# A change to a kernel

A Trainium2 kernel in raw Bass. Each change is traced through the code before it is run; then its result is given, and at the end why.

## The inputs

From the reference program:

~~~python
D_MODEL = 1024
BATCH = 1
SEQ = 512
DEPTH = 1
HEAD_DIM = 64
SB_WIDTH = D_MODEL // 2
N_HEADS_SB = SB_WIDTH // HEAD_DIM
DSA_WIDTH = D_MODEL // 2
N_HEADS_DSA = DSA_WIDTH // HEAD_DIM
KV_DIM = HEAD_DIM
IDX_HEADS = 8
IDX_DIM = 64
INDEX_TOPK_MAX = 256
BLOCK_Q = 128
REL_BUCKETS = 32
REL_MAX_DIST = 128
N_EXPERTS = 16
N_GROUPS = 4
EXPERTS_PER_GROUP = N_EXPERTS // N_GROUPS
TOP_K = 2
D_EXPERT = D_MODEL // 2
N_MOD = 6
EPS = 1e-6
IN_SIZES = [SB_WIDTH, SB_WIDTH, SB_WIDTH,
            DSA_WIDTH, KV_DIM, KV_DIM,
            IDX_HEADS * IDX_DIM, IDX_DIM, IDX_HEADS,
            D_MODEL, D_MODEL]
N_IN = int(sum(IN_SIZES))
IN_OFFSETS = [int(o) for o in np.cumsum(IN_SIZES)[:-1]]
kernel_name = "hybrid_stickbreak_dsa_grouped_moe_adaln"
_drawn_inputs = setup_inputs
def setup_inputs(seed: int = 0) -> dict:
    key = jax.random.key(seed)
    ks = jax.random.split(key, 20)
    f32 = jnp.float32
    nrm = lambda k, shape, s: jax.random.normal(k, shape, f32) * s
    return {
        "x": nrm(ks[0], (BATCH, SEQ, D_MODEL), 1.0),
        "c": nrm(ks[1], (BATCH, D_MODEL), 1.0),
        "w_ada": nrm(ks[2], (DEPTH, D_MODEL, N_MOD * D_MODEL), 0.5 * D_MODEL ** -0.5),
        "b_ada": nrm(ks[3], (DEPTH, N_MOD * D_MODEL), 0.02),
        "norm1_g": 1.0 + nrm(ks[4], (DEPTH, D_MODEL), 0.02),
        "w_in": nrm(ks[5], (DEPTH, D_MODEL, N_IN), D_MODEL ** -0.5),
        "q_norm_g": 1.0 + nrm(ks[6], (DEPTH, HEAD_DIM), 0.02),
        "k_norm_g": 1.0 + nrm(ks[7], (DEPTH, KV_DIM), 0.02),
        "rel_bias": nrm(ks[8], (REL_BUCKETS, N_HEADS_DSA), 0.5),
        "w_o_a": nrm(ks[9], (DEPTH, SB_WIDTH, D_MODEL), SB_WIDTH ** -0.5),
        "w_o_b": nrm(ks[10], (DEPTH, DSA_WIDTH, D_MODEL), DSA_WIDTH ** -0.5),
        "w_out": nrm(ks[11], (DEPTH, D_MODEL, D_MODEL), D_MODEL ** -0.5),
        "norm2_g": 1.0 + nrm(ks[12], (DEPTH, D_MODEL), 0.02),
        "router_w": nrm(ks[13], (D_MODEL, N_EXPERTS), D_MODEL ** -0.5),
        "router_b": nrm(ks[14], (N_EXPERTS,), 0.01),
        "w_gate": nrm(ks[15], (DEPTH, N_EXPERTS, D_MODEL, D_EXPERT), D_MODEL ** -0.5),
        "w_up": nrm(ks[16], (DEPTH, N_EXPERTS, D_MODEL, D_EXPERT), D_MODEL ** -0.5),
        "w_down": nrm(ks[17], (DEPTH, N_EXPERTS, D_EXPERT, D_MODEL), D_EXPERT ** -0.5),
    }
def setup_inputs(seed=0):
    import zlib
    import numpy as np
    out = dict(_drawn_inputs(seed))
    spreads = {}
    factors = {'norm1_g': 5.329,
     'q_norm_g': 8.0,
     'k_norm_g': 8.0,
     'rel_bias': 3.441,
     'norm2_g': 3.106,
     'router_b': 3.045}
    for name, (base, spread) in spreads.items():
        noise = np.random.default_rng([zlib.crc32(name.encode()), seed]).standard_normal(out[name].shape)
        drawn = base * np.exp(spread * noise) if base else spread * noise
        out[name] = __import__('jax').numpy.asarray(drawn.astype(out[name].dtype))
    for name, factor in factors.items():
        out[name] = (out[name] * factor).astype(out[name].dtype)
    return out
~~~

## The kernel

This version passes the check below. Parts that the changes do not touch are left out, as marked.

~~~python
from contextlib import ExitStack
import numpy as np
import concourse.bass as bass
from concourse import mybir
F32 = mybir.dt.float32
F32R = mybir.dt.float32r
BF16 = mybir.dt.bfloat16
I32 = mybir.dt.int32
ALU = mybir.AluOpType
ACT = mybir.ActivationFunctionType
AX = mybir.AxisListType
P = 128
D = 1024
S = 512
KD = D // P
NT = S // P
DH = 64
HEADS = 8
HW = HEADS * DH
# ... lines 20 to 28 left out
SCALE = DH ** -0.5
# ... lines 30 to 36 left out
C_QI = C_KVB + 2 * DH
C_KI = C_QI + HW
C_WI = C_KI + DH
C_GA = C_WI + HEADS
KVW = 2 * DH + HEADS
# ... lines 42 to 56 left out
def hybrid_layer(nc, x, c, w_ada, b_ada, norm1_g, w_in, q_norm_g, k_norm_g, rel_bias, w_o_a, w_o_b,
# ... lines 58 to 74 left out
    qkn = at("qkn", [NT, 10, DH], F32, 112)
# ... lines 76 to 85 left out
    kiT = at("kiT", [S], F32, 168)
    kbT = at("kbT", [S], F32, 170)
    vwT = at("vwT", [S], F32, 170)
# ... lines 89 to 99 left out
    qk_sq = at("qk_sq", [NT, 10, DH], F32, 152)
# ... lines 101 to 146 left out
    ident = tiny("ident", [P])
# ... lines 148 to 152 left out
    before = tiny("before", [P])
# ... lines 154 to 167 left out
    qkg = tiny("qkg", [2 * DH])
# ... lines 169 to 182 left out
    with ExitStack() as ctx:
# ... lines 184 to 201 left out
        PARTS = [(0,), (1,), (2, 3), (4, 5), (6, 7)]
        C_V = 2 * DH
        VW = DH + HEADS
        C_Q = C_V + VW
# ... lines 206 to 208 left out
        def add_mq(ks):
            nk = len(ks)
            rows = w_in[0][P * ks[0]:P * ks[0] + P * nk].rearrange("(k p) n -> p k n", p=P)
            add_w("mq", [(0, DH, rows[:, :, C_KI:C_KI + DH]),
                         (DH, C_V + DH, rows[:, :, C_KVB:C_KVB + 2 * DH]),
                         (C_V + DH, C_Q, rows[:, :, C_WI:C_WI + HEADS]),
# ... lines 215 to 221 left out
        for ks in PARTS:
# ... lines 223 to 226 left out
        add_in("qa", C_QA)
        add_in("ka", C_KA)
# ... lines 229 to 248 left out
        N_RAW = len(chunks)
# ... lines 250 to 277 left out
        st_bias, st_mod, st_out = sem("st_bias"), sem("st_mod"), sem("st_out")
# ... lines 279 to 283 left out
        bias_ps, bias_sb = sem("bias_ps"), sem("bias_sb")
        seg_ready = sem("seg_ready")
        kvT_sb, kv_ps, ld_ki = sem("kvT_sb"), sem("kv_turned"), sem("ld_ki_copy")
        evac = [sem("evac_low"), sem("evac_high")]
# ... lines 288 to 290 left out
        mod1_ps, mod1_sb, h_full, xT_dve = (sem(n) for n in ("mod1_ps", "mod1_sb", "h_full", "xT_by_dve"))
# ... lines 292 to 321 left out
        SEGS = [("misc", 1, None), ("qb", 0, False), ("qa", 1, True), ("ada1", 0, None),
                ("ka", 1, True), ("ada2", 1, None), ("qi", 0, True), ("va", 1, False)]
# ... lines 324 to 327 left out
        def seg_done(name, m):
            return 4 * seg_at[name] + m + 1
        def half_before(name):
            half = SEGS[seg_at[name]][1]
            return 4 * sum(1 for _, h, _ in SEGS[:seg_at[name]] if h == half)
        def bank(name, m):
            return ps[4 * SEGS[seg_at[name]][1] + m]
        used, n_used = [], 0
        for n, ch in enumerate(chunks):
# ... lines 337 to 341 left out
            elif n == first[name][-1]:
                used.append((seg_ready, seg_done("qb" if name == "mq" else name, 3)))
# ... lines 344 to 363 left out
        def _(sp):
# ... lines 365 to 385 left out
            def stage_loads(X, e, b, first_):
                z0 = 0 if first_ else 10 - 6 * b
                for cc in range(4 if first_ else 6):
# ... lines 389 to 398 left out
                    elif z < 10:
                        sp.wait_ge(seg_ready, seg_done("wo1", 3))
# ... lines 401 to 429 left out
        def _(pool):
# ... lines 431 to 438 left out
            link(pool.memset(ident[:, :], 0.0))
            tri(ident, 1.0, ALU.not_equal, 0, 1, -1)
# ... lines 441 to 461 left out
            pool.dma_start(qkg[:, 0:DH], q_norm_g.partition_broadcast(P).rearrange("p a d -> p (a d)")).then_inc(ld_small, 16)
            pool.dma_start(qkg[:, DH:2 * DH], k_norm_g.partition_broadcast(P).rearrange("p a d -> p (a d)")).then_inc(ld_small, 16)
# ... lines 464 to 470 left out
            pool.dma_start(bias_d, bv_sb[0:HEADS, :]).then_inc(st_bias, 16)
            pool.wait_ge(kv_ps, 1)
            pool.dma_start(kiT[DH:2 * DH, :], kiT[0:DH, :]).then_inc(ld_ki, 16)
# ... lines 474 to 476 left out
            pool.wait_ge(evac[0], half_before("ada1") + 4)
            pool.dma_start(mod_d[0], modrow[0:1, :]).then_inc(st_mod, 16)
            pool.wait_ge(evac[1], half_before("ada2") + 4)
            pool.dma_start(mod_d[1], modrow[0:1, :]).then_inc(st_mod, 16)
            for i in range(1, NT):
# ... lines 482 to 485 left out
                if i == 2:
                    pool.wait_ge(st_bias, 16)
# ... lines 488 to 501 left out
            pool.wait_ge(seg_ready, seg_done("ob1", 3))
# ... lines 503 to 516 left out
                pool.indirect_dma_start(out[0], bass.IndirectOffsetOnAxis(slot_tok[:, X % N_EXP:X % N_EXP + 1], 0),
                                        (ys_last if X % N_EXP == N_EXP - 1 else ys)[:, :], None, compute_op=ALU.add).then_inc(scat, 16)
            def fetch(X):
                pool.wait_ge(idx_ok, X + 1)
                if X >= 2:
                    pool.wait_ge(hg_ps, 2 * X - 2)
                pool.indirect_dma_start(gx[X % 2][:, :], None, rows_d,
                                        bass.IndirectOffsetOnAxis(slot_tok[:, X % N_EXP:X % N_EXP + 1], 0)
                                        ).then_inc(rows_in[X % 2], 16)
            def expert_pass(X0):
                if X0:
                    pool.wait_ge(scat, 16 * X0)
                fetch(X0)
                if X0 == 0:
                    pool.memset(fetch_mark[:, :], 0.0).then_inc(fetch_begun, 1)
                fetch(X0 + 1)
                for X in range(X0, X0 + N_EXP, 2):
                    if X > X0:
                        scatter(X - 2)
                    if X + 2 < X0 + N_EXP:
                        fetch(X + 2)
                        fetch(X + 3)
                    if X > X0:
                        scatter(X - 1)
                scatter(X0 + N_EXP - 2)
                scatter(X0 + N_EXP - 1)
            pool.wait_ge(st_rows, 16 * NT)
            expert_pass(0)
            pool.wait_ge(route_ok, 1)
            more = pool.value_load(over[0:1, 0:1], min_val=0, max_val=1)
            with pool.If(more > 0):
                for p in range(1, PASSES):
                    expert_pass(p * N_EXP)
                pool.nop()
        @block.tensor
        def _(pe):
            def split_ready(n):
                pe.wait_ge(chunk_split, n + 1)
            def three(o, a, b, start, stop):
                pe.matmul(o, a[0], b[1], start=start, stop=False)
                pe.matmul(o, a[1], b[0], start=False, stop=False)
                return pe.matmul(o, a[0], b[0], start=False, stop=stop)
            def wpart(w, k, n0, n1):
                s_ = spl_slot[w]
# ... lines 561 to 567 stand in the diff
                    split_ready(n)
# ... lines 569 to 574 stand in the diff
                            xs = slice(0, S) if stationary else slice(P * m, P * m + P)
                            xx = tuple(part[:, kk, xs] for part in X)
                            if stationary:
                                last = three(bank(name, m)[:, :], wpart(w_of[n], k, P * m, P * m + P), xx, go, end)
                            else:
                                last = three(bank(name, m)[:, :], xx, wpart(w_of[n], k, 0, 512), go, end)
                        if ci == len(raws) - 1:
                            last.then_inc(seg_ready, 1)
                        elif m == 3:
                            last.then_inc(w_used, 1)
            def ada_seg(part):
                name = f"ada{part}"
                if half_before(name):
                    pe.wait_ge(evac[SEGS[seg_at[name]][1]], half_before(name))
                pe.wait_ge(chunk_split, first[name][-1] + 1)
                for m in range(4):
                    pe.matmul(bank(name, m)[:, :], ones[:, :], acc[part % 2][:, 512 * m:512 * m + 512],
                              start=True, stop=True).then_inc(seg_ready, 1)
            pe.wait_ge(early_ok, 1)
            def x_turned(tt, k, dst):
                return pe.transpose(ps[dst][:, P * tt:P * tt + P], xres[:, tt, P * k:P * k + P], ident[:, :])
            pe.wait_ge(ld_bg, 32)
            pe.matmul(ps[7][:, 256:256 + 3 * KD], bgrow[0:3 * KD, :], ident[0:3 * KD, 0:3 * KD], start=True, stop=True
                      ).then_inc(bg_ps, 1)
            def mod1_sums(u):
                split_ready(mod1_last[u])
                for j in range(2 * len(PARTS[u])):
                    last = pe.matmul(mod1_at(u, j, j + 1), accm[u % 2][:, P * j:P * j + P], ones[:, 0:1],
                                     start=True, stop=True)
                last.then_inc(mod1_ps, 1)
            H = (act_hi, act_lo)
            def keep_clock(n, o, cols):
# ... lines 607 to 612 stand in the diff
                if u in (1, 2):
                    keep_clock(5, ps[6][:, 3 * P:4 * P].rearrange("p (c s) -> p c s", c=1), 1)
                ks = PARTS[u]
                n = first["mq"][u]
                w = w_of[n]
                s_ = spl_slot[w]
                wide = CH // len(ks)
                split_ready(n)
                final = u == len(PARTS) - 1
                def wp(i, n0, n1):
                    return w_hi[s_][:, wide * i + n0:wide * i + n1], w_lo[s_][:, wide * i + n0:wide * i + n1]
                for i, kk in enumerate(ks):
                    pe.wait_ge(hT_sp, kk + 1)
                    if kk == 0:
                        pe.wait_ge(xT_dve, 1)
                    last = three(bank("misc", 0)[:, :], wp(i, 0, C_V), tuple(x_[:, kk, :] for x_ in H), kk == 0, kk == KD - 1)
                if u == 0:
                    for tt in range(NT):
                        turned = x_turned(tt, KD - 1, 0)
                    turned.then_inc(xT_ps, 1)
                    pe.wait_ge(xT_dve, 2)
                if final:
                    last.then_inc(seg_ready, 1)
                for i, kk in enumerate(ks):
                    last = three(bank("misc", 1)[0:VW, :], wp(i, C_V, C_Q), tuple(x_[:, kk, :] for x_ in H), kk == 0, kk == KD - 1)
                if final:
                    last.then_inc(seg_ready, 3)
# ... lines 640 to 647 stand in the diff
                                  ).then_inc(bias_ps, 1)
                    if m == 3 and final:
                        pe.wait_ge(bias_sb, 1)
                        pe.matmul(ps[7][0:HEADS, 0:BIAS_LEN - 512], rel_sb[0:BUCKETS, :], oh_sb[0:BUCKETS, 512:BIAS_LEN],
                                  start=True, stop=True).then_inc(bias_ps, 1)
                    for i, kk in enumerate(ks):
                        last = three(bank("qb", m)[:, :], tuple(x_[:, kk, P * m:P * m + P] for x_ in H),
                                     wp(i, C_Q, MQW), kk == 0, kk == KD - 1)
                    if final:
                        last.then_inc(seg_ready, 1)
                if not final:
                    last.then_inc(w_used, 1)
            pe.wait_ge(bg_sb, 1)
            mod1_sums(0)
            for tt in range(NT):
                pe.wait_ge(h_rows, tt + 1)
                for k in range(KD - 1):
                    last = x_turned(tt, k, k)
# ... lines 666 to 685 stand in the diff
                return t[o:o + DH, h // 2, c0:c1]
            def z(m):
                hp, i = STEPS[m]
                if m >= 2:
                    pe.wait_ge(a_ready, m - 1)
                for r in range(2):
                    last = pe.matmul(zt[m % 2][:, r, 0:S - P * i], head(kaT, 2 * hp + r, P * i, P * i + P),
                                     head(qaT, 2 * hp + r, P * i, S), start=True, stop=False, skip_group_check=True)
                last.then_inc(z_ps, 1)
            def z_ahead():
                pe.wait_ge(evac[0], half_before("oa0"))
                z(0)
                z(1)
            seg("va", H, z_ahead)
            def suffix(m):
                hp, i = STEPS[m]
                pe.wait_ge(sp_ready, m + 1)
                for r in range(2):
                    pe.matmul(zt[m % 2][:, r, 0:S - P * i], negtri[:, :], sp_tile(hp, i)[:, r, :], start=False, stop=False,
                              skip_group_check=True)
                if NT - 1 - i >= 2:
                    pe.wait_ge(sp_sum, 2 * hp + NT - 2 - i)
                for r in range(2):
                    if i < NT - 1:
                        pe.matmul(zt[m % 2][:, r, P:S - P * i], negones[:, :], sp_tile(hp, i + 1)[:, r, :],
                                  start=False, stop=False, skip_group_check=True)
                    last = pe.matmul(zt[m % 2][:, r, 0:P], identb[:, :], neg_ge[:, :], start=False, stop=True,
                                     skip_group_check=True)
                last.then_inc(s_ps, 1)
            def av_a(hp):
                pe.wait_ge(a_ready, NT * (hp + 1))
                if hp:
                    pe.wait_ge(oa_sp, hp)
                for i in range(NT):
                    for r in range(2):
                        o = DH * r
                        a = P * hp + o
                        last = pe.matmul(ps[4][o:o + DH, P * i:S], va[:, i, a:a + DH], ab[i][:, r, :], start=(i == 0),
                                         stop=(i == NT - 1), skip_group_check=True)
                last.then_inc(oa_ps, 1)
            n_side = [0]
            def side_task(kind, a, hp):
                n = n_side[0]
                n_side[0] += 1
                if n:
                    pe.wait_ge(side_sb, n)
                if kind == "idx":
                    if n == 0:
                        pe.wait_ge(ld_ki, 16)
                    for r in range(2):
                        last = pe.matmul(sd[:, r, 0:P * (a + 1)], head(qiT, 2 * hp + r, P * a, P * a + P),
                                         kiT[DH * r:DH * r + DH, 0:P * (a + 1)], start=True, stop=True,
                                         skip_group_check=True)
                else:
                    pe.wait_ge(qk_norm, 1)
                    for q in range(2 if a < 2 else 1):
                        t = 2 * a + q
                        for tt in range(NT):
                            last = pe.transpose(sd[:, q, P * tt:P * tt + P],
                                                qkn[:, tt, 2 * t:2 * t + 2].rearrange("p h d -> p (h d)"), ident[:, :])
# ... lines 746 to 763 left out
            for m, (hp, i) in enumerate(STEPS):
# ... lines 765 to 776 left out
                if m == 0:
                    pe.wait_ge(evac[1], half_before("ob0"))
            AVB = {2 * n + 2: (n // 2, n % 2) for n in range(2 * NT)}
            def logits(p):
# ... lines 781 to 784 left out
                for r in range(2):
                    pe.matmul(zt[p % 2][:, r, 0:n], head(qbT, 2 * hp + r, P * i, P * i + P),
                              kbT[DH * r:DH * r + DH, 0:n], start=True, stop=False, skip_group_check=True)
# ... lines 788 to 793 left out
            def turn(p):
                i, hp = UNITS[p]
                pe.wait_ge(p_norm, p + 1)
                for r in range(2):
                    if p:
                        pe.wait_ge(pT_sb, 2 * (p - 1) + r + 1)
                    for b in range(i + 1):
                        last = pe.transpose(ps[4 + r][:, P * b:P * b + P], lrow[p % 2][:, r, P * b:P * b + P], ident[:, :])
                    last.then_inc(pT_ps, 1)
            def av_b(i, g):
# ... lines 804 to 807 left out
                for b in range(i + 1):
                    for r in range(2):
                        o = DH * r
                        heads = pT[n % 2][:, b, :].rearrange("p (e r s) -> p e r s", e=2, r=2)[:, :, r, :]
                        last = pe.matmul(ps[6][o:o + DH, 0:2 * P].rearrange("p (e s) -> p e s", e=2),
                                         vb[:, b, o:o + DH], heads, start=(b == 0), stop=(b == i), skip_group_check=True)
# ... lines 814 to 833 left out
            seg("oa0", oaT)
# ... lines 835 to 837 left out
            seg("ob0", obT)
            seg("oa1", oaT)
            seg("ob1", obT)
# ... lines 841 to 843 left out
            seg("wo0", H, merged_all)
            n_turned = [0]
            def turn_x1(half, tt):
# ... lines 847 to 851 left out
                for k in range(4):
                    a = 512 * half + P * k
                    last = pe.transpose(ps[n % 3][:, P * k:P * k + P], xres[:, tt, a:a + P], ident[:, :])
# ... lines 855 to 878 left out
            pe.wait_ge(evac[1], half_before("wo1"))
            def out_cols(m, ci, k0, k1):
                split_ready(wo1[ci])
                for k in range(k0, k1):
                    kk = 4 * ci + k
                    last = three(bank("wo1", m)[:, :], tuple(x_[:, kk, P * m:P * m + P] for x_ in H),
                                 wpart(w_of[wo1[ci]], k, 0, 512), kk == 0, kk == KD - 1)
                if k1 == 4:
                    if ci:
                        last.then_inc(seg_ready, 1)
# ... lines 889 to 923 left out
            def turn_rows(X, b):
# ... lines 925 to 927 left out
                for u in range(2):
                    for j in range(4):
                        kk = 4 * u + j
                        last = pe.transpose(ps[2 + u][:, P * j:P * j + P], gx[b][:, P * kk:P * kk + P], ident[:, :])
# ... lines 932 to 1000 left out
            def turn_hid(X):
                pe.wait_ge(hid_ok, X + 1)
                for f in range(4):
                    t = pe.transpose(ps[4][:, P * f:P * f + P], silu[:, P * f:P * f + P], ident[:, :])
# ... lines 1005 to 1053 left out
        def _(act):
# ... lines 1055 to 1058 left out
                act.wait_ge(act_chain, n_chain[0])
            def high(n):
                w = w_of[n]
                act.wait_ge(raw_in[raw_slot[n]], fill[n])
                if spl_prev[w] is not None:
                    act.wait_ge(*used[spl_prev[w]])
                nk = chunks[n][1]
                top = max(b for _, b, _ in chunks[n][2])
                act.activation(cols(w_hi[spl_slot[w]], 0, top, nk), cols(raw[raw_slot[n]], 0, top, nk), ACT.Copy
                               ).then_inc(hi_ready, 1)
            act.wait_ge(ld_c, 16)
            act.activation(sc_col[:, :], c_col[:, :], ACT.Silu).then_inc(sc_ready, 1)
            act.preload_act_table_set("sqrt_and_others")
            act.wait_ge(early_ok, 1)
            for tt in range(NT):
                act.wait_ge(ld_x[tt], 16)
                act.activation(junk1[tt % 2][:, :], xres[:, tt, :], ACT.Square, accum_out=st[:, tt, 0:1]).then_inc(h_ss, 1)
                act.wait_ge(h_ss, tt + 1)
                act.activation(st[:, tt, 1:2], st[:, tt, 0:1], ACT.Sqrt, bias=epsc[:, 0:1], scale=1.0 / D).then_inc(h_sd, 1)
            raws = [n for n in range(N_RAW) if n in w_of]
            todo = iter(raws)
            def x_copy(k, src):
                act.activation(xT[:, k, :], ps[src][:, :], ACT.Copy).then_inc(xT_sb, 1)
            def h_high(u):
                act.wait_ge(mod1_sb, u + 1)
                for k in PARTS[u]:
                    src = xT[:, k, :] if k else ps[0][:, :]
                    if k:
                        act.wait_ge(xT_sb, 4)
                        act.wait_ge(xT_dve, 3)
                    act.activation(hfull[:, k % 4, :], src, ACT.Identity, bias=mod1[:, 0, k:k + 1],
                                   scale=mod1[:, 1, k:k + 1]).then_inc(h_full, 1)
                    act.wait_ge(h_full, k + 1)
                    act.activation(act_hi[:, k, :], hfull[:, k % 4, :], ACT.Copy).then_inc(hT_hi, 1)
            high(next(todo))
            act.wait_ge(xT_ps, 1)
            h_high(0)
            for k in (1, 2, 3):
                x_copy(k, k)
            act.wait_ge(xT_ps, 2)
            x_copy(KD - 1, 0)
            high(next(todo))
            h_high(1)
            for u in range(2, len(PARTS)):
# ... lines 1103 to 1109 stand in the diff
                    act.wait_ge(seg_ready, seg_done(name, m))
                    act.activation(dst[:, m, :], bank(name, m)[:, :], ACT.Copy, scale=scale).then_inc(evac[half], 1)
            def mod_rows(part):
                name = f"ada{part}"
                if part == 2:
                    act.wait_ge(st_mod, 16)
                for m in range(4):
# ... lines 1117 to 1151 stand in the diff
            n_side = [0]
            def side_task(kind, a, hp):
                n = n_side[0]
                n_side[0] += 1
                act.wait_ge(side_ps, n + 1)
                if kind == "idx":
                    k = HP * (a - 1) + hp
                    if k:
                        act.wait_ge(score_ok, 2 * k)
                    act.activation(rel[:, :, 0:P * (a + 1)], sd[:, :, 0:P * (a + 1)], ACT.Relu).then_inc(side_sb, 1)
                elif a < 2:
                    act.activation(qbT[:, 2 * a:2 * a + 2, :], sd[:, :, :], ACT.Copy, scale=SCALE).then_inc(side_sb, 1)
                else:
                    act.activation(kbT[:, :], sd[:, 0, :], ACT.Copy).then_inc(side_sb, 1)
            def soft(m):
                hp, i = STEPS[m]
                t = sp_tile(hp, i)[:, :, :]
                act.wait_ge(z_ps, m + 1)
                free = NT * (hp - 1) if i >= 2 else NT * hp
                if free > 0:
                    act.wait_ge(s_ps, free)
                link(act.activation(t, zt[m % 2][:, :, 0:S - P * i], ACT.Abs))
                link(act.activation(t, t, ACT.Exp, scale=-1.0))
                act.activation(t, t, ACT.Ln, bias=1.0).then_inc(z_soft, 1)
            def weights(m):
                hp, i = STEPS[m]
                act.wait_ge(s_ps, m + 1)
                if hp:
                    act.wait_ge(oa_ps, hp)
                act.activation(ab[i][:, :, :], zt[m % 2][:, :, 0:S - P * i], ACT.Exp).then_inc(a_ready, 1)
            def oa_high(hp):
                act.wait_ge(oa_ps, hp + 1)
                act.activation(oaT[0][:, hp, :], ps[4][:, :], ACT.Copy).then_inc(oa_hi, 1)
            n_gate = [0]
            def gate_rows(triples):
                while n_gate[0] < min(triples // 8, 16):
                    b = n_gate[0]
                    n_gate[0] += 1
                    act.wait_ge(gate_ps, b + 1)
                    g = g_a if b < KD else g_b
                    act.activation(g[:, b % KD, :], ps[7][:, :], ACT.Copy).then_inc(gate_sb, 1)
                    if b % 2:
                        high(next(todo))
            soft(0)
            soft(1)
            high(next(todo))
# ... lines 1198 to 1221 left out
            def pT_copy(p):
# ... lines 1223 to 1226 left out
                for r in range(2):
                    h = 2 * hp + r
                    act.wait_ge(pT_ps, 2 * p + r + 1)
                    act.activation(pT[n % 2][:, 0:i + 1, P * (h % 4):P * (h % 4) + P],
                                   ps[4 + r][:, 0:P * (i + 1)].rearrange("p (b s) -> p b s", b=i + 1), ACT.Copy
                                   ).then_inc(pT_sb, 1)
            def ob_high(n):
                i, g = n // 2, n % 2
                act.wait_ge(ob_ps, n + 1)
                act.activation(obT[0][:, 2 * g:2 * g + 2, P * i:P * i + P],
                               ps[6][:, 0:2 * P].rearrange("p (e s) -> p e s", e=2), ACT.Copy).then_inc(ob_hi, 1)
# ... lines 1238 to 1255 left out
            assert next(todo) == first["oa1"][0] + 0
            high(first["oa1"][0])
            high(next(todo))
            def merge_high(k):
                act.wait_ge(merged_ok, k + 1)
                act.wait_ge(gate_ps, 16)
                act.activation(act_hi[:, k, :], g_a[:, k, :], ACT.Copy).then_inc(m_hi, 1)
            for k in range(KD // 2):
                merge_high(k)
            high(next(todo))
            for k in range(KD // 2, KD):
                merge_high(k)
            for nxt in todo:
                high(nxt)
# ... lines 1270 to 1281 left out
            def x1_copy(half, tt):
# ... lines 1283 to 1287 left out
                act.activation(dst, ps[n % 3][:, :].rearrange("p (k s) -> p k s", k=4), ACT.Copy).then_inc(x1T_act, 1)
            def high_e(z, zi, turn):
# ... lines 1290 to 1299 left out
                act.activation(e_hi[s_][:, :], e_raw[r][:, :], ACT.Copy).then_inc(e_top, 1)
# ... lines 1301 to 1319 left out
            def hg_high(X, b):
                for u in range(2):
                    act.wait_ge(hg_ps, 2 * X + u + 1)
                    act.activation(hgT_hi[:, b, 4 * u:4 * u + 4, :], ps[2 + u][:, :].rearrange("p (k s) -> p k s", k=4),
                                   ACT.Copy).then_inc(hg_hi, 1)
            def stage(X, Y, b, first_, last_):
# ... lines 1326 to 1342 left out
                if last_:
                    act.activation(hidT_hi[:, 0:2, :], ps[4][:, 0:2 * P].rearrange("p (k s) -> p k s", k=2), ACT.Copy
# ... lines 1345 to 1347 left out
                    act.activation(hidT_hi[:, 2:4, :], ps[4][:, 2 * P:4 * P].rearrange("p (k s) -> p k s", k=2), ACT.Copy
                                   ).then_inc(hidT_h2, 1)
                    return
                act.activation(hidT_hi[:, :, :], ps[4][:, :].rearrange("p (k s) -> p k s", k=4), ACT.Copy
# ... lines 1352 to 1372 left out
        @block.vector
        def _(dve):
            n_chain = [0]
            def link(ins):
                n_chain[0] += 1
                ins.then_inc(dve_chain, 1)
                dve.wait_ge(dve_chain, n_chain[0])
            def low(n):
                w = w_of[n]
                dve.wait_ge(hi_ready, w + 1)
                top = max(b for _, b, _ in chunks[n][2])
                s_ = spl_slot[w]
                hi, lo, r = (cols(t, 0, top, chunks[n][1]) for t in (w_hi[s_], w_lo[s_], raw[raw_slot[n]]))
                dve.tensor_tensor(lo, r, hi.bitcast(F32), ALU.subtract).then_inc(chunk_split, 1)
            def ada_step(n):
                part, k = int(chunks[n][0][3]), n_ada[0] % KD
                n_ada[0] += 1
                if k == 0:
                    dve.wait_ge(ld_bada[part], 16)
                dve.wait_ge(raw_in[raw_slot[n]], fill[n])
                a = acc[part % 2][:, :]
                dve.scalar_tensor_tensor(out=a, in0=raw[raw_slot[n]][:, :], scalar=sc_col[:, k:k + 1], in1=a,
                                         op0=ALU.mult, op1=ALU.add).then_inc(chunk_split, 1)
                dve.wait_ge(chunk_split, n + 1)
            n_ada = [0]
            todo = iter(range(N_RAW))
            def raw_chunks(count):
                for _ in range(count):
                    n = next(todo, None)
                    if n is not None:
                        low(n) if n in w_of else ada_step(n)
            def x_scaled(tt):
                dve.wait_ge(h_sd, tt + 1)
                link(dve.reciprocal(st[:, tt, 1:2], st[:, tt, 1:2]))
                dve.tensor_scalar(xres[:, tt, :], xres[:, tt, :], st[:, tt, 1:2], None, ALU.mult).then_inc(h_rows, 1)
            def x_copy(k):
                dve.wait_ge(xT_ps, 1)
                dve.tensor_copy(xT[:, k, :], ps[k][:, :]).then_inc(xT_dve, 1)
            def mod1_cols(u):
                ks = PARTS[u]
                dve.wait_ge(mod1_ps, u + 1)
                for i, k in enumerate(ks):
                    dve.scalar_tensor_tensor(out=mod1[:, 1, k:k + 1], in0=mod1_at(u, i, i + 1), scalar=bg[:, 1, k:k + 1],
                                             in1=bg[:, 2, k:k + 1], op0=ALU.add, op1=ALU.mult)
# ... lines 1417 to 1424 stand in the diff
            def mod1_step(u, k0, k1):
                n_ = KD // len(PARTS[u])
                width = 2 * P * len(PARTS[u])
                a = accm[u % 2][:, 0:width]
                for k in range(k0, k1):
                    if k % n_ == 0:
                        n = mod1_at_work[0] = next(todo)
                        dve.wait_ge(raw_in[raw_slot[n]], fill[n])
                    n = mod1_at_work[0]
                    q = k % n_
                    w_ = raw[raw_slot[n]][:, width * q:width * q + width]
                    if k == 0:
                        last = dve.tensor_scalar(a, w_, sc_col[:, 0:1], None, ALU.mult)
                    else:
                        last = dve.scalar_tensor_tensor(out=a, in0=w_, scalar=sc_col[:, k:k + 1], in1=a, op0=ALU.mult,
                                                        op1=ALU.add)
                    if q == n_ - 1:
                        last.then_inc(chunk_split, 1)
                        dve.wait_ge(chunk_split, n + 1)
                    else:
                        link(last)
            mod1_at_work = [0]
            dve.wait_ge(sc_ready, 1)
            mod1_step(0, 0, 6)
            dve.wait_ge(bg_ps, 1)
            dve.tensor_copy(bg[:, :, :].rearrange("p a k -> p (a k)"), ps[7][:, 256:256 + 3 * KD]).then_inc(bg_sb, 1)
            dve.wait_ge(bg_sb, 1)
            link(dve.tensor_scalar(bg[:, 1, :], bg[:, 1, :], 1.0, None, ALU.add))
            mod1_step(0, 6, KD)
            x_scaled(0)
            x_scaled(1)
            mod1_cols(0)
            x_scaled(2)
            x_scaled(3)
            raw_chunks(1)
            x_copy(4)
            x_copy(5)
            h_low(0)
            x_copy(6)
            mod1_step(1, 0, KD)
            raw_chunks(1)
            mod1_cols(1)
            mod1_step(2, 0, 2)
# ... lines 1468 to 1478 stand in the diff
                dve.wait_ge(bias_ps, r + 1)
                dve.tensor_copy(bv_sb[0:HEADS, 512 * r:512 * r + n_], ps[7][0:HEADS, 0:n_]).then_inc(bias_sb, 1)
            raw_chunks(first["va"][0] - N_EARLY - 1)
            dve.wait_ge(evac[0], half_before("ada1"))
            dve.wait_ge(evac[1], half_before("qa"))
            qv = qkn[:, :, :, :].rearrange("p t h d -> p (t h d)")
            link(dve.tensor_tensor(qk_sq[:, :, :, :].rearrange("p t h d -> p (t h d)"), qv, qv, ALU.mult))
            dve.tensor_reduce(st[:, :, :], qk_sq[:, :, :, :], AX.X, ALU.add).then_inc(qk_var, 1)
            dve.wait_ge(qk_sd, 1)
            link(dve.reciprocal(st[:, :, :], st[:, :, :]))
            for tt in range(NT):
                link(dve.tensor_tensor(qkn[:, tt], qkn[:, tt], st[:, tt, :].unsqueeze(2).broadcast_to([P, 10, DH]), ALU.mult))
            dve.wait_ge(ld_small, 64)
            for tt in range(NT):
                dve.tensor_tensor(qkn[:, tt, 0:8], qkn[:, tt, 0:8],
                                  qkg[:, 0:DH].unsqueeze(1).broadcast_to([P, 8, DH]), ALU.mult)
                last = dve.tensor_tensor(qkn[:, tt, 8:10], qkn[:, tt, 8:10],
                                         qkg[:, DH:2 * DH].unsqueeze(1).broadcast_to([P, 2, DH]), ALU.mult)
            last.then_inc(qk_norm, 1)
            raw_chunks(3)
            def softplus(m):
                hp, i = STEPS[m]
                t = sp_tile(hp, i)
                dve.wait_ge(z_soft, m + 1)
                link(dve.scalar_tensor_tensor(out=t[:, :, :], in0=zt[m % 2][:, :, 0:S - P * i], scalar=0.0, in1=t[:, :, :],
                                              op0=ALU.max, op1=ALU.add))
                dve.tensor_tensor(t[:, :, 0:P], t[:, :, 0:P], before[:, :].unsqueeze(1).broadcast_to([P, 2, P]), ALU.mult
                                  ).then_inc(sp_ready, 1)
            def sums(m):
                hp, i = STEPS[m]
                if i not in (1, 2):
                    return
                dve.wait_ge(s_ps, m + 1)
                t = sp_tile(hp, i)
                dve.tensor_tensor(t[:, :, P:], t[:, :, P:], sp_tile(hp, i + 1)[:, :, :], ALU.add).then_inc(sp_sum, 1)
            def oa_low(hp):
                dve.wait_ge(oa_hi, hp + 1)
                dve.tensor_tensor(oaT[1][:, hp, :], ps[4][:, :], oaT[0][:, hp, :].bitcast(F32), ALU.subtract
                                  ).then_inc(oa_sp, 1)
            n_side, rounds = [0], []
            def side_task(kind, a, hp):
                n = n_side[0]
                n_side[0] += 1
# ... lines 1522 to 1552 left out
            def gate_splits(triples):
                while n_gate[0] < min(triples // 8, 16):
                    b = n_gate[0]
                    n_gate[0] += 1
                    if b % 2:
                        raw_chunks(1)
            softplus(0)
            for m, (hp, i) in enumerate(STEPS):
                if m + 1 < len(STEPS):
                    softplus(m + 1)
                if m == 0:
                    raw_chunks(1)
# ... lines 1565 to 1621 left out
            def gated(name):
                half, k = int(name[2]), {"a": 0, "b": 1}[name[1]]
                dve.wait_ge(gate_sig, 2 * half + k + 1)
                for m in range(4):
                    j = 4 * half + m
                    dve.wait_ge(seg_ready, seg_done(name, m))
                    t = (g_a, g_b)[k][:, j, :]
                    dve.tensor_tensor(t, bank(name, m)[:, :], t, ALU.mult).then_inc(evac[k], 1)
                    if k:
                        dve.wait_ge(evac[1], half_before(name) + m + 1)
# ... lines 1632 to 1637 left out
            raw_chunks(1)
            gated("ob0")
            raw_chunks(1)
# ... lines 1641 to 1643 left out
            raw_chunks(1)
# ... lines 1645 to 1647 left out
            def residual(half, m):
                name = f"wo{half}"
                dve.wait_ge(seg_ready, seg_done(name, m))
                t = etmp[m % 2][:, :]
                a = slice(512 * half, 512 * half + 512)
                dve.tensor_tensor(t, bank(name, m)[:, :], gate1[:, a], ALU.mult).then_inc(evac[half], 1)
                dve.wait_ge(evac[half], half_before(name) + m + 1)
# ... lines 1655 to 1689 left out
            raw_chunks(2)
# ... lines 1691 to 1694 left out
            raw_chunks(1)
# ... lines 1696 to 1912 left out
~~~

## The check

Each version is built for the chip and then run in the instruction-level simulator with its race detector on. The run must end, and the outputs must be finite and agree with the reference within bounds. A version can fail by a data race, a semaphore race, a deadlock, NaN or inf, wrong values, a read of memory that it has not written, or a refusal by the build. The simulator fills memory that was never written with NaN and refuses most reads of bytes that still belong to an earlier tile.

## Change 1, to the kernel above

~~~diff
--- before.py
+++ after.py
@@ -561,7 +561,8 @@
                 return (w_hi[s_][:, 512 * k + n0:512 * k + n1], w_lo[s_][:, 512 * k + n0:512 * k + n1])
             def seg(name, X, between=None):
                 stationary = SEGS[seg_at[name]][2]
-                if half_before(name):
+                by_bank = name in ("qa", "ka")
+                if half_before(name) and not by_bank:
                     pe.wait_ge(evac[SEGS[seg_at[name]][1]], half_before(name))
                 raws = first[name]
                 for ci, n in enumerate(raws):
@@ -569,6 +570,10 @@
                     if ci and between:
                         between()
                     for m in range(4):
+                        if ci == 0 and name == "qa" and m == 1:
+                            pe.wait_ge(evac[1], half_before("qa"))
+                        if ci == 0 and name == "ka":
+                            pe.wait_ge(evac[1], half_before("ka") - 3 + m)
                         for k in range(4):
                             kk = 4 * ci + k
                             go, end = ci == 0 and k == 0, ci == len(raws) - 1 and k == 3
@@ -607,6 +612,18 @@
                 for _ in range(n):
                     pe.matmul(o, ident[:, :], iota[:, :].unsqueeze(1).broadcast_to([P, cols, P]), start=False, stop=False,
                               skip_group_check=True)
+            def kv_turned():
+                pe.wait_ge(xT_dve, 3)
+                pe.wait_ge(kvT_sb, 1)
+                for tt in range(NT):
+                    last = pe.transpose(bank("misc", 2)[:, DH * tt:DH * tt + DH], kiT[DH:2 * DH, P * tt:P * tt + P],
+                                        ident[DH:2 * DH, DH:2 * DH])
+                last.then_inc(kv_ps, 1)
+                pe.wait_ge(kvT_sb, 2)
+                for tt in range(NT):
+                    last = pe.transpose(bank("misc", 1)[:, VW * tt:VW * tt + VW], vwT[0:VW, P * tt:P * tt + P],
+                                        ident[0:VW, 0:VW])
+                last.then_inc(kv_ps, 1)
             def mq_part(u):
                 if u == 1:
                     pe.wait_ge(const_ready, 2)
@@ -640,8 +657,10 @@
                 if u == 0:
                     pe.wait_ge(xT_sb, 4)
                 for m in range(4):
-                    if m == 2 and not final:
+                    if m == (2 if u < 2 else 1) and not final:
                         mod1_sums(u + 1)
+                    if m == 3 and final:
+                        kv_turned()
                     if m == 1 and final:
                         pe.wait_ge(ld_rel, 32)
                         pe.matmul(ps[7][0:HEADS, 0:512], rel_sb[0:BUCKETS, :], oh_sb[0:BUCKETS, 0:512], start=True, stop=True
@@ -666,20 +685,9 @@
             last.then_inc(xT_ps, 1)
             for u in range(len(PARTS)):
                 mq_part(u)
-            pe.wait_ge(xT_dve, 3)
-            pe.wait_ge(kvT_sb, 1)
-            for tt in range(NT):
-                last = pe.transpose(bank("misc", 2)[:, DH * tt:DH * tt + DH], kiT[DH:2 * DH, P * tt:P * tt + P],
-                                    ident[DH:2 * DH, DH:2 * DH])
-            last.then_inc(kv_ps, 1)
-            pe.wait_ge(kvT_sb, 2)
-            for tt in range(NT):
-                last = pe.transpose(bank("misc", 0)[:, VW * tt:VW * tt + VW], vwT[0:VW, P * tt:P * tt + P], ident[0:VW, 0:VW])
-            last.then_inc(kv_ps, 1)
             pe.wait_ge(bias_sb, 2)
             seg("qa", H)
-            ada_seg(1)
-            seg("ka", H)
+            seg("ka", H, lambda: ada_seg(1))
             seg("qi", H, lambda: ada_seg(2))
             def head(t, h, c0, c1):
                 o = DH * (h % 2)
@@ -1103,7 +1111,6 @@
                 high(next(todo))
                 h_high(u)
             high(next(todo))
-            high(next(todo))
             def seg_copy(name, dst, scale=1.0):
                 half = SEGS[seg_at[name]][1]
                 for m in range(4):
@@ -1117,35 +1124,40 @@
                     act.wait_ge(seg_ready, seg_done(name, m))
                     act.activation(modrow[0:1, 512 * m:512 * m + 512], bank(name, m)[0:1, :], ACT.Copy
                                    ).then_inc(evac[SEGS[seg_at[name]][1]], 1)
+            def qb_copy(m):
+                act.wait_ge(seg_ready, seg_done("qb", m))
+                act.activation(qkn[:, m, 0:8, :].rearrange("p h d -> p (h d)"), bank("qb", m)[:, :], ACT.Copy
+                               ).then_inc(evac[0], 1)
             act.wait_ge(seg_ready, seg_done("misc", 0))
             act.activation(kiT[:, :], bank("misc", 0)[:, :], ACT.Copy).then_inc(kvT_sb, 1)
             act.wait_ge(seg_ready, seg_done("misc", 3))
             act.activation(vwT[0:VW, :], bank("misc", 1)[0:VW, :], ACT.Copy).then_inc(kvT_sb, 1)
-            for m in range(4):
-                act.wait_ge(seg_ready, seg_done("qb", m))
-                act.activation(qkn[:, m, 0:8, :].rearrange("p h d -> p (h d)"), bank("qb", m)[:, :], ACT.Copy
-                               ).then_inc(evac[0], 1)
+            qb_copy(0)
+            qb_copy(1)
+            high(next(todo))
             act.wait_ge(kv_ps, 2)
-            vw = bank("misc", 0)[:, 0:NT * VW].rearrange("p (t n) -> p t n", t=NT)
+            vw = bank("misc", 1)[:, 0:NT * VW].rearrange("p (t n) -> p t n", t=NT)
             for c_ in range(2):
                 act.activation(vb[:, :, DH * c_:DH * c_ + DH], vw[:, :, 0:DH], ACT.Copy)
             act.activation(wi[:, :, :], vw[:, :, DH:VW], ACT.Copy).then_inc(evac[1], 2)
             kr = bank("misc", 2)[:, 0:NT * DH].rearrange("p (t n) -> p t n", t=NT)
             act.activation(qkn[:, :, 8, :], kr, ACT.Copy)
             act.activation(qkn[:, :, 9, :], kr, ACT.Copy).then_inc(evac[1], 2)
+            qb_copy(2)
+            qb_copy(3)
             high(next(todo))
             act.wait_ge(st_bias, 16)
-            high(next(todo))
             seg_copy("qa", qaT, SCALE)
             high(next(todo))
             mod_rows(1)
             high(next(todo))
             seg_copy("ka", kaT)
             high(next(todo))
-            mod_rows(2)
             high(next(todo))
             act.wait_ge(qk_var, 1)
             act.activation(st[:, :, :], st[:, :, :], ACT.Sqrt, bias=epsc[:, 0:1], scale=1.0 / DH).then_inc(qk_sd, 1)
+            mod_rows(2)
+            high(next(todo))
             seg_copy("qi", qiT)
             high(next(todo))
             act.preload_act_table_set("natural_log_exp_and_others")
@@ -1417,8 +1429,10 @@
                 a, b = ks[0], ks[-1] + 1
                 dve.tensor_tensor(mod1[:, 0, a:b], mod1_at(u, len(ks), 2 * len(ks)), bg[:, 0, a:b], ALU.add
                                   ).then_inc(mod1_sb, 1)
-            def h_low(u):
+            def h_low(u, between=None):
                 for k in PARTS[u]:
+                    if between and k != PARTS[u][0]:
+                        between()
                     dve.wait_ge(hT_hi, k + 1)
                     dve.tensor_tensor(act_lo[:, k, :], hfull[:, k % 4, :], act_hi[:, k, :].bitcast(F32), ALU.subtract
                                       ).then_inc(hT_sp, 1)
@@ -1468,11 +1482,14 @@
             h_low(1)
             mod1_step(2, 2, KD)
             for u in range(2, len(PARTS)):
+                raw_chunks(1)
                 mod1_cols(u)
-                raw_chunks(1)
-                h_low(u)
                 if u + 1 < len(PARTS):
-                    mod1_step(u + 1, 0, KD)
+                    mod1_step(u + 1, 0, 2)
+                    h_low(u, lambda: mod1_step(u + 1, 2, 3))
+                    mod1_step(u + 1, 3, KD)
+                else:
+                    h_low(u)
             raw_chunks(1)
             for r in range(2):
                 n_ = (512, BIAS_LEN - 512)[r]
~~~

### Trace

1. Hunks in order.
- `seg`: the opening `evac[1]` wait is dropped for `qa` and `ka`; per-bank waits are added in the `m` loop (ps[4..7]).
- New `kv_turned()`: transposes into misc 2 (ps[6]) and misc 1 (ps[5]; formerly misc 0, ps[4]).
- `mq_part`: `mod1_sums(u + 1)` moves to m == 1 for u >= 2; `kv_turned()` is called at m == 3 of the last part.
- PE main line: the inline transposes are gone; `ada_seg(1)` runs inside `ka`.
- ACT: one `high` moves later, `qb_copy` is split around the kv copies, `vw` reads ps[5], other `high` calls shift, and `mod_rows(2)` goes after the sqrt.
- DVE: `h_low` gains `between`; `raw_chunks(1)` precedes `mod1_cols`; `mod1_step` is split 0..2, 2..3, 3..8.

2. Numbers. From SEGS, seg_ready reaches 4 for misc, 5..8 for qb, 9..12 for qa, 13..16 for ada1, 17..20 for ka, 21..24 for ada2, 25..28 for qi. `half_before`: qa = 4, ada1 = 4, ka = 8, ada2 = 12, qi = 8, va = 16.

3. Can `qa` m=0 overwrite ps[4] while it is read? It has no evac wait. The ps[4] reader is the kiT copy, `then_inc(kvT_sb, 1)`, and `kv_turned` on PE does `pe.wait_ge(kvT_sb, 1)` before qa. The second reader, `vw`, now reads `bank("misc", 1)`, ps[5]. So ps[4] is free. At m=1 PE waits `evac[1] >= 4`; ACT gives +2 after wi (vb and wi read ps[5]) and +2 after the two kr copies (ps[6]), so m=1, 2 and 3 are covered. ps[7] was used by bias: `pe.wait_ge(bias_sb, 2)` precedes qa. Closed.

4. `ka` waits `8 - 3 + m`: 5, 6, 7, 8. `seg_copy("qa")` raises evac[1] to 5 after ps[4], 6 after ps[5], 7, then 8 after ps[7]. Only ACT increments it at this stage, on a strict FIFO queue. Each bank is drained before its overwrite, and ACT reading ps[5] beside PE writing ps[4] uses different banks. The ci=1 trip needs no further wait.

5. Does `kv_turned` touch a busy bank? ps[6]: the x_copy(6) read is covered by `xT_dve >= 3`, which stays. ps[5]: the misc-1 group ended with seg_ready +3; ACT copied vwT and raised kvT_sb to 2, awaited before the transposes. Width is 4*72 = 288 of 512 columns. The unseen `mod1_at` bank was last written by mod1_sums(4) in part 3; the final part's `hT_sp` waits for k = 6, 7 pass through h_high(4), hence mod1_sb 5, so DVE has finished reading it. kiT's upper half is rewritten by Pool only after kv_ps 1.

6. Is there a cycle at the final part? PE at m == 3 needs kvT_sb 2 and bias_sb 1. ACT order: high(mq4), h_high(4), high(qa0), kiT, vwT, qb_copy(0), qb_copy(1), high(qa1), then kv_ps. kvT_sb needs seg_ready 4 only, given before the qb matmuls. high(qa0) waits on an earlier mq part. If high(qa1) reuses mq4's slot it waits seg_ready 8; PE reaches 8 without anything later from ACT. bias_sb 1 needs DVE past `raw_chunks(1)`, that is low(qa0), whose high is already issued; bias_ps 1 came at m == 1. No cycle.

7. Are vb, wi and qkn written too early? kv_ps 2 can now arrive before qb m=3 and before the second bias matmul read their operands. Addresses of vb, wi and oh_sb are left out, as is the number of split slots. With two slots, high(qa1) waits for seg_ready 8 first and orders those writes after both. qkn was already being written by qb_copy(0) while PE ran later m, and act_hi/act_lo stay live into qa, so they cannot share these outputs. No printed line shows an overlap.

8. High counts. Old, from qa0 to the natural_log preload: nine calls. New: qa0, qa1, ka0, [qa copy], ka1, [mod_rows 1], qi0, [ka copy], qi1, va0, [sqrt], [mod_rows 2], va1, [qi copy], next: nine. Iterator order is unchanged.

9. Deadlock around ka and ada1? PE: ka ci=0, split_ready(ka1), ada_seg(1), ka ci=1. high(ka0) precedes the qa copy and needs at most qa0 used; qa0 needs evac[1] 4, already raised. high(ka1) needs at most seg_ready 12 and precedes mod_rows(1), which waits 13..16. So ka1 is split before ACT blocks on ada1. ada_seg(1) waits evac[0] 4, reached by qb_copy(3), which comes before high(ka0). seg_ready still rises ada1 then ka. high(qi0) needs at most ka ci=0.

10. Deadlock around the sqrt? ACT waits qk_var before mod_rows(2). DVE must split everything before va, qi1 included; high(qi0) and high(qi1) precede the wait, and ada steps need only loads and acc. high(va0), with two slots, waits for qi ci=0, which PE runs before ada_seg(2) once evac[0] is 8, given by mod_rows(1). DVE's evac[0] 4 and evac[1] 4 are earlier. PE's ada_seg(2) needs evac[1] 12, from the ka copy. va waits 16, raised by mod_rows(2). Pool's wait for 16 holds likewise. Closed.

11. DVE loop. u=2: low(mq2), cols(2), step(3, 0, 2), h_low k=2, step k=2, h_low k=3, step 3..8. Chunk order stays mq then mod1: n_ = 4, a chunk is taken at k=0 and k=4, and `mod1_at_work` carries it over the split. PARTS 2..4 each hold two k, so `between` runs exactly once; the lambda reads u in its own iteration. u=4 takes the else branch. low(mq_u) before cols(u) needs high(mq_u), which ACT issues before h_high(u); its slot waits for part u-2 at most, whose mod1_sums(u-1) input DVE has finished. accm: step(u+1) overwrites the half read by mod1_sums(u-1); mod1_cols(u) waited mod1_ps u+1, which follows it. hfull: cols(4) comes after h_low(2), guarding rows 2 and 3. Each link still follows its accumulate.

12. mod1_sums at m == 1 for u = 2, 3: it waits split of mod1_last[u+1], which DVE produces from ACT and loads without PE's later m. The keep_clock trips, u = 1 and 2, see the same sums as before.

13. Forecast: no fault follows from the printed lines. The riskiest new access is qa m=0 into ps[4] without an evac wait, closed by `pe.wait_ge(kvT_sb, 1)` and the vw move to ps[5]. The residual doubt is the hidden placement of vb, wi and oh_sb, and the slot counts.

Verdict before the run: it passes the check (chance of passing: 83 in 100).

### Result

The version passed the check. It also gave the right result on a Trainium2 chip.

## Why change 1 passed

A near version failed with a data race:

~~~text
RaceCondition: Single-core race (core 0)
WRITE(qaT_73) without proper synchronization with prior op READ(bv_sb_88) that updates st_bias to 16, but this WRITE only waited on st_bias >= 0. The prior op is SDMA packets on SWDGE queue 0 (qPoolDynamic) engines 0,1,2,3,4,5,6,7 (#10 on engine 0).
Prior Instruction I-755 :  PL DMACopy wait:S[bias_sb]>=2 out=[dt.float32@bias_scratch_set:[[640, 8], [1, 640]]] in=[dt.float32@bv_sb_88_set:[[640, 8], [1, 640]]] queue=qPoolDynamic mode=Copy oob_is_err=True cce_op=AluOpType.bypass single_packet=False ant_dge_precooked=False  update:S[st_bias]+=16
[cut]
~~~

From that version to this one:

~~~diff
--- before.py
+++ after.py
@@ -1147,6 +1147,6 @@
             qb_copy(3)
             high(next(todo))
+            act.wait_ge(st_bias, 16)
             seg_copy("qa", qaT, SCALE)
-            act.wait_ge(st_bias, 16)
             high(next(todo))
             mod_rows(1)
~~~

The easiest place to break is ACT's first write of `qaT`. Pool's `pool.dma_start(bias_d, bv_sb[0:HEADS, :]).then_inc(st_bias, 16)` reads `bv_sb`, and the message sets the `qaT` write against that read, so the two share bytes (their `at` lines are not printed). The change removes the `high(next(todo))` after `act.wait_ge(st_bias, 16)` but leaves the wait ahead of `seg_copy("qa", qaT, SCALE)`.

In the near version the wait stood after the copy. The message says exactly that: the WRITE to `qaT_73` "only waited on st_bias >= 0" while I-755 reads `bv_sb_88`. PE's `pe.wait_ge(bias_sb, 2)` before `qa` cannot replace it: I-755 itself waits `S[bias_sb]>=2`, so that value shows the DMA may start, not that it has read. The DMA page of the Trainium skill gives the deciding rule: only the full 16 on the completion semaphore shows that a DMA is done.

The bank changes hold as well. `qa` m=0 into ps[4] follows `pe.wait_ge(kvT_sb, 1)` and `vw` now reads ps[5]. m=1 waits `evac[1]` >= 4, and `ka` waits 5, 6, 7, 8 against one increment per `qa` copy. Whether the near version's race does harm on a chip was not run.

The trace in hindsight. The forecast was right. The PSUM and cycle steps (3 to 6, 9, 10) decided it, and their counts recompute: `half_before` 4, 4, 8, 12, 8, 16 and nine `high` calls on each side. The trace never mentions `st_bias`, although its hunk drops a `high` beside that wait, so the SBUF hazard that the near version hit went unexamined. Step 7 rested on left-out addresses and an assumed two split slots; steps 9 and 10 also lean on the slot count. The passing run settles the doubt over `vb`, `wi` and `oh_sb`: no race was reported for them. `bv_sb` under `qaT` was the overlap worth asking about.

To carry over. When waits and copies on one engine are reordered, check for each kept wait on a DMA's semaphore that it still precedes the first write to bytes that DMA reads; a semaphore that only lets the DMA start does not cover that write.
